# A change to a kernel

A Trainium2 kernel in Tile. Each change is traced through the code before it is run; then its result is given, and at the end why.

## The inputs

From the reference program:

~~~python
D_MODEL = 1024
BATCH = 1
SEQ = 1024
DEPTH = 4
N_MIXERS = 4
EPS = 1e-6
CONV_WIDTH = 1024
CONV_K = 3
FOX_HEADS = 8
FOX_HEAD_DIM = 128
FOX_WIDTH = FOX_HEADS * FOX_HEAD_DIM
Q_BLOCK = 128
GDN_HEADS = 8
GDN_HEAD_DIM = 128
GDN_WIDTH = GDN_HEADS * GDN_HEAD_DIM
GDN_CONV_K = 4
GDN_CHUNK = 64
SWA_HEADS = 16
SWA_KV_HEADS = 4
SWA_GROUP = SWA_HEADS // SWA_KV_HEADS
SWA_HEAD_DIM = 64
SWA_WIDTH = SWA_HEADS * SWA_HEAD_DIM
SWA_KV_WIDTH = SWA_KV_HEADS * SWA_HEAD_DIM
WINDOW = 128
ROPE_THETA = 10000.0
N_CONV_LAYERS = (DEPTH + 3) // 4
N_FOX_LAYERS = (DEPTH + 2) // 4
N_GDN_LAYERS = (DEPTH + 1) // 4
N_SWA_LAYERS = DEPTH // 4
kernel_name = "hybrid_interleaved_mixers"
_drawn_inputs = setup_inputs
def setup_inputs(seed: int = 0) -> dict:
    key = jax.random.key(seed)
    ks = jax.random.split(key, 24)
    f32 = jnp.float32
    D = D_MODEL
    def lin(k, shape):
        return jax.random.normal(k, shape, f32) * (shape[-2] ** -0.5)
    x = jax.random.normal(ks[0], (BATCH, SEQ, D), f32)
    offset = jax.random.randint(ks[1], (BATCH, 1), 0, 1024, dtype=jnp.int32)
    positions = offset + jnp.arange(SEQ, dtype=jnp.int32)[None, :]
    norm_w = 1.0 + 0.1 * jax.random.normal(ks[2], (DEPTH, D), f32)
    final_norm_w = 1.0 + 0.1 * jax.random.normal(ks[3], (D,), f32)
    conv_w_in = lin(ks[4], (N_CONV_LAYERS, D, 4 * CONV_WIDTH))
    conv_w_conv = jax.random.normal(ks[5], (N_CONV_LAYERS, CONV_K, CONV_WIDTH), f32) * (CONV_K ** -0.5)
    conv_w_out = lin(ks[6], (N_CONV_LAYERS, CONV_WIDTH, D))
    fox_w_in = lin(ks[7], (N_FOX_LAYERS, D, 4 * FOX_WIDTH + FOX_HEADS))
    fox_b_f = jax.random.uniform(ks[8], (N_FOX_LAYERS, FOX_HEADS), f32, 1.0, 5.0)
    fox_w_out = lin(ks[9], (N_FOX_LAYERS, FOX_WIDTH, D))
    gdn_w_in = lin(ks[10], (N_GDN_LAYERS, D, 4 * GDN_WIDTH + 2 * GDN_HEADS))
    gdn_w_conv = jax.random.normal(ks[11], (N_GDN_LAYERS, GDN_CONV_K, 3 * GDN_WIDTH), f32) * (GDN_CONV_K ** -0.5)
    gdn_a_log = jnp.log(jax.random.uniform(ks[12], (N_GDN_LAYERS, GDN_HEADS), f32, 1.0, 16.0))
    dt = jnp.exp(jax.random.uniform(ks[13], (N_GDN_LAYERS, GDN_HEADS), f32, math.log(1e-3), math.log(1e-1)))
    gdn_dt_bias = dt + jnp.log(-jnp.expm1(-dt))
    gdn_norm_w = 1.0 + 0.1 * jax.random.normal(ks[14], (N_GDN_LAYERS, GDN_HEAD_DIM), f32)
    gdn_w_out = lin(ks[15], (N_GDN_LAYERS, GDN_WIDTH, D))
    swa_w_in = lin(ks[16], (N_SWA_LAYERS, D, 2 * SWA_WIDTH + 2 * SWA_KV_WIDTH))
    swa_sinks = 0.5 * jax.random.normal(ks[17], (N_SWA_LAYERS, SWA_HEADS), f32)
    swa_w_out = lin(ks[18], (N_SWA_LAYERS, SWA_WIDTH, D))
    return {"x": x, "positions": positions, "norm_w": norm_w, "final_norm_w": final_norm_w,
            "conv_w_in": conv_w_in, "conv_w_conv": conv_w_conv, "conv_w_out": conv_w_out,
            "fox_w_in": fox_w_in, "fox_b_f": fox_b_f, "fox_w_out": fox_w_out,
            "gdn_w_in": gdn_w_in, "gdn_w_conv": gdn_w_conv, "gdn_a_log": gdn_a_log, "gdn_dt_bias": gdn_dt_bias,
            "gdn_norm_w": gdn_norm_w, "gdn_w_out": gdn_w_out,
            "swa_w_in": swa_w_in, "swa_sinks": swa_sinks, "swa_w_out": swa_w_out}
def setup_inputs(seed=0):
    import zlib
    import numpy as np
    out = dict(_drawn_inputs(seed))
    spreads = {}
    factors = {'swa_sinks': 22.402}
    for name, (base, spread) in spreads.items():
        noise = np.random.default_rng([zlib.crc32(name.encode()), seed]).standard_normal(out[name].shape)
        drawn = base * np.exp(spread * noise) if base else spread * noise
        out[name] = __import__('jax').numpy.asarray(drawn.astype(out[name].dtype))
    for name, factor in factors.items():
        out[name] = (out[name] * factor).astype(out[name].dtype)
    return out
~~~

## The kernel

This version passes the check below. Parts that the changes do not touch are left out, as marked.

~~~python
import itertools
import math
from contextlib import ExitStack
import numpy as np
import concourse.bass as bass
import concourse.tile as tile
from concourse import bass_utils, mybir
from concourse.masks import make_identity
from concourse._compat import with_exitstack
F32 = mybir.dt.float32
F32R = mybir.dt.float32r
I32 = mybir.dt.int32
# ... lines 13 to 16 left out
DRAM = bass.MemoryType.DRAM
P = 128
D = 1024
S = 1024
NC_ = D // P
NH = 2
HT = S // NH
EPS = 1e-6
WB = 6
EB = 6
# ... lines 27 to 35 left out
class Core:
    def __init__(self, ctx, tc, a):
# ... lines 38 to 43 left out
        self.wp = ec(tc.tile_pool(name="wp", bufs=1))
        self.wk = ec(tc.tile_pool(name="wk", bufs=1))
        self.small = ec(tc.tile_pool(name="small", bufs=2))
        self.ps = ec(tc.tile_pool(name="ps", bufs=1, space=PSUM))
        self.dram = ec(tc.tile_pool(name="dram", bufs=1, space=DRAM))
        self.hhi = [[self.place("hhi", c, h, F32R) for h in range(NH)] for c in range(NC_)]
        self.hlo = [[self.place("hlo", c, h, F32R) for h in range(NH)] for c in range(NC_)]
        self.Y = [[self.place("y", c, h) for h in range(NH)] for c in range(NC_)]
# ... lines 52 to 62 left out
    def place(self, nm, c, h, dt=F32):
        return self.act.tile([P, HT], dt, name=f"{nm}{c}_{h}")
    def params(self):
# ... lines 66 to 69 left out
        self.pcol, at = {}, 0
        for nm, r in rows:
            src = a[nm].flatten().rearrange("(r p) -> r p", p=P)
            nc.sync.dma_start(out=prow[at:at + r, :], in_=src)
            self.pcol[nm] = at
            at += r
        taps = self.tmp("hf", 2)[:96, :P]
# ... lines 77 to 89 left out
    def col(self, nm, i):
        j = self.pcol[nm] + i
        return self.par[:, j:j + 1]
    def psum(self, tag, bufs=None):
        n = {"pj": 3, "tr": 2}.get(tag, 1) if bufs is None else bufs
        return self.ps.tile([P, 512], F32, name="ps_" + tag, tag=tag, bufs=n)
    def load_w(self, src, cols=P, eng=None, keep=None):
        return [self.load_wk(src[j * 512:(j + 1) * 512, :], cols, eng, None if keep is None else f"{keep}_{j}")
                for j in range(2)]
    def load_wk(self, src, cols, eng=None, keep=None):
        return self.split_w(self.raw_wk(src, cols), cols, eng, keep)
    def raw_wk(self, src, cols):
        raw = self.wp.tile([P, 4, P], F32, name="wraw", bufs=3)
        self.nc.sync.dma_start(out=raw[:, :, :cols], in_=src.rearrange("(c p) n -> p c n", p=P))
        return raw
    def split_w(self, raw, cols, eng=None, keep=None):
        nc = self.nc
        if keep is None:
            hi = self.wp.tile([P, 4, P], F32R, name="whi", bufs=WB)
            lo = self.wp.tile([P, 4, P], F32R, name="wlo", bufs=WB)
        else:
            hi, lo = (self.fin.tile([P, 4, P], F32R, name=f"w{q}{keep}") for q in "hl")
        nc.scalar.copy(hi[:, :, :cols], raw[:, :, :cols])
        (eng or nc.gpsimd).tensor_tensor(lo[:, :, :cols], raw[:, :, :cols], hi[:, :, :cols].bitcast(F32), op=ALU.subtract)
        return hi, lo
    def proj(self, w, half, m=P):
        return finish(self.proj_steps(w, half, m))
    def proj_steps(self, w, half, m=P, ps=None, cs=range(NC_), ts=slice(0, HT)):
        nc = self.nc
        ps = self.psum("pj") if ps is None else ps
        for c in cs:
            hi, lo = w[c // 4]
            hi, lo = hi[:, c % 4, :m], lo[:, c % 4, :m]
            xhi, xlo = self.hhi[c][half][:, ts], self.hlo[c][half][:, ts]
            o = ps[:m, :ts.stop - ts.start]
            nc.tensor.matmul(o, hi, xhi, start=(c == 0), stop=False)
            nc.tensor.matmul(o, hi, xlo, start=False, stop=False)
# ... lines 127 to 151 stand in the diff
            self.nc.sync.dma_start(out=t, in_=src[r * 512:(r + 1) * 512, c0:c0 + P].rearrange("(c p) n -> p c n", p=P))
            return t
        own = lambda: p.tile([P, 4, P], F32, name="wr", bufs=4)
        shared = lambda: self.wp.tile([P, 4, P], F32, name="wraw", bufs=3)
        return [load(own(), 0, a), load(shared(), 1, b), load(own(), 0, b), load(shared(), 1, a)]
    def split_quad(self, p, raws):
        nc = self.nc
        a0, b1, b0, a1 = raws
# ... lines 160 to 163 left out
        nc.vector.tensor_tensor(b0, a0, b0, op=ALU.subtract)
        nc.vector.tensor_tensor(a0, s1, a0, op=ALU.subtract)
# ... lines 166 to 168 left out
        nc.vector.tensor_tensor(a1, a1, a0, op=ALU.subtract)
        yield self.split_w(a1, P)
        yield self.split_w(b1, P)
    def quad_steps(self, p, ws):
        nc = self.nc
        h = lambda cs, half: [(self.hhi[c][half], self.hlo[c][half]) for c in cs]
        lo4, hi4 = range(4), range(4, 8)
        e = lambda: p.tile([P, HT], F32, name="e", bufs=EB)
        def product(ps, x, start, stop):
            whi, wlo = next(ws)
# ... lines 179 to 186 left out
        nc.scalar.copy(p1, X)
        yield None
        Z = self.psum("pj")
        product(Z, self.mix[0], True, True)
        p5 = e()
        nc.scalar.copy(p5, Z)
        yield None
        product(X, self.mix[1], False, True)
        u2 = e()
        nc.scalar.copy(u2, X)
        yield None
        Y = self.psum("pj")
        product(Y, h(hi4, 0), True, True)
        nc.vector.tensor_tensor(p1, Y, p1, op=ALU.add)
        yield 0, p1
        product(X, self.mix[2], False, True)
# ... lines 203 to 209 left out
    def tmp(self, name, bufs=1):
        return self.wk.tile([P, HT], F32, name=name, tag=name, bufs=bufs)
# ... lines 212 to 215 left out
        ps = yield from self.proj_steps(w, half)
        y = self.Y[c][half]
        nc.scalar.activation(y, ps, AF.Tanh, scale=0.5)
        nc.vector.scalar_tensor_tensor(y, y, 1.0, ps, op0=ALU.add, op1=ALU.mult)
    def split_y(self, c, half, eng=None, y=None):
        nc = self.nc
        y = self.Y[c][half] if y is None else y
        nc.scalar.copy(self.hhi[c][half], y)
        (eng or nc.vector).tensor_tensor(self.hlo[c][half], y, self.hhi[c][half].bitcast(F32), op=ALU.subtract)
# ... lines 225 to 231 left out
    def rms_rows(self, rs):
# ... lines 233 to 237 left out
        rb = self.psum("tr")
        nc.tensor.matmul(rb, self.ones, dg[:, :, :], start=True, stop=True)
        return rb
    def norm_half(self, layer, half, rs):
        nc = self.nc
        rb = self.rms_rows(rs)
        for c in range(NC_):
            hf = self.tmp("xr" if c % 2 else "hf", 2)
# ... lines 246 to 248 left out
            eng = nc.gpsimd if c % 2 else nc.vector
            eng.tensor_tensor(self.hlo[c][half], hf, self.hhi[c][half].bitcast(F32), op=ALU.subtract)
    def start(self, layer, wsrc, st):
        nc = self.nc
        x = self.a["x"]
        E = mybir.EngineType
        scratch = itertools.cycle(("t", "e", "e", "e"))
        bufs = {"t": 2, "e": EB}
        xb, raws = [], []
        for b in range(8):
            xb.append(st.tile([P, D], F32, name="xb", bufs=8))
            n = 2 if b == 3 else 1
            for q in range(n):
                qs = slice(q * D // n, (q + 1) * D // n)
                nc.sync.dma_start(out=xb[b][:, qs], in_=x[0, b * P:(b + 1) * P, qs])
            if b == 3:
                prow = self.params()
            for i in {3: (0, 1, 2), 7: (3,)}.get(b, ()) if wsrc else ():
                raws.append(self.raw_wk(wsrc[i // 2][i % 2 * 512:(i % 2 + 1) * 512, :], P))
        self.pre = []
        ssqs, rss, pts = [], [], [{}, {}]
        def stats(half, b, qs, q):
            src = xb[half * 4 + b][:, qs]
            jk = st.tile([P, D], mybir.dt.bfloat16, name="e", bufs=EB)[:, qs]
            ssq = ssqs[half][:, b, q:q + 1]
            if q:
                nc.vector.tensor_tensor_reduce(jk, src, src, 1.0, 0.0, ALU.mult, ALU.add, ssq)
            else:
                nc.scalar.activation(jk, src, AF.Square, accum_out=ssq)
        def turn(half, b, c):
            pt = pts[half][c]
            nc.tensor.transpose(pt[:, b * P:(b + 1) * P], xb[half * 4 + b][:, c * P:(c + 1) * P], self.ident)
        def arrive(half, c):
            if c >= NC_:
# ... lines 283 to 287 left out
            nc.scalar.copy(self.Y[c][half], pts[half][c])
        with self.tc.manual_schedule(engines={E.PE, E.Activation, E.DVE}):
            for half in range(NH):
                ssqs.append(self.small.tile([P, 4, 2], F32, name="ssq"))
            for c, t in enumerate(("sc", "sc", "ov", "pj", "pj", "pj")):
                pts[0][c] = self.psum(t, {"sc": 2}.get(t))
            for b in range(4):
                for q in range(2):
                    stats(0, b, slice(q * 512, (q + 1) * 512), q)
                for c in pts[0]:
                    turn(0, b, c)
            sm = self.small.tile([P, 4], F32, name="sm")
            nc.vector.tensor_tensor(sm, ssqs[0][:, :, 0], ssqs[0][:, :, 1], op=ALU.add)
            rs = self.rstd_from(sm, 4)
# ... lines 302 to 308 stand in the diff
            self.pre.append([self.split_w(raw, P) for raw in raws[2:3]])
            for half in range(NH):
# ... lines 311 to 318 stand in the diff
                        arrive(half, c + (2 if half else AHEAD))
                        lows.append((c, hf))
                    if c:
                        e, hf = lows.pop(0)
                        nc.vector.tensor_tensor(self.hlo[e][half], hf, self.hhi[e][half].bitcast(F32), op=ALU.subtract)
                    if half == 0 and c in (1, 2, 3, 4):
                        stats(1, c - 1, slice(0, D), 0)
                    if half == 0 and c == 4:
                        self.pre[1] += [self.split_w(raw, P) for raw in raws[3:]]
                    if half == 0 and c == 5:
                        rs = self.rstd_from(ssqs[1][:, :, 0], 4)
                    if half == 0 and c == 7:
                        rb = self.rms_rows(rs)
                        self.rb.append(rb)
# ... lines 333 to 335 left out
    def residual(self, c):
        for half in range(NH):
            self.nc.sync.dma_start(out=self.xd[c][half], in_=self.Y[c][half])
    def out_half(self, half, wload, nxt):
        nc = self.nc
        last = nxt is None
        acc = self.tmp("acc")
        ots = {}
        early = []
        for fo in range(0 if half else 3):
            w = wload(fo)
            early.append((w, (yield from self.proj_steps(w, half, cs=range(NC_ - 1)))))
        if early:
            yield 0
        for fo in range(NC_):
            xr = self.tmp("xr", 2)
            nc.sync.dma_start(out=xr, in_=self.xd[fo][half])
            if early:
                w, ps = early.pop(0)
                ps = yield from self.proj_steps(w, half, ps=ps, cs=(NC_ - 1,))
            else:
                w = wload(fo, fo if last and fo > 5 else None)
                if last and fo > 5:
                    self.kept[fo] = w
                ps = yield from self.proj_steps(w, half)
            y = self.Y[fo][half]
            nc.vector.tensor_tensor(y, ps, xr, op=ALU.add)
            if not last:
                nc.sync.dma_start(out=self.xd[fo][half], in_=y)
            if fo == 0:
                nc.scalar.activation(acc, y, AF.Square)
            else:
                sq = self.tmp("hf", 2)
# ... lines 369 to 383 left out
    def out_last(self, wload):
# ... lines 385 to 388 left out
        for qr in range(2):
            ts = slice(qr * 256, (qr + 1) * 256)
            bs = range(2 * qr, 2 * qr + 2)
            acc = self.tmp("acc")[:, 0:256]
            order = [6, 7, 4, 5, 0, 1, 2, 3]
            for i, fo in enumerate(order):
                xr = self.tmp("xr", 2)[:, 0:256]
# ... lines 396 to 399 left out
                ps = yield from self.proj_steps(w[fo], 1, ts=ts)
                if ends:
                    ends.pop(0)()
                y = self.Y[fo][1][:, ts]
                nc.vector.tensor_tensor(y, ps[:, 0:256], xr, op=ALU.add)
                if i == 0:
                    nc.scalar.activation(acc, y, AF.Square)
                else:
                    sq = self.tmp("hf", 2)[:, 0:256]
                    nc.scalar.activation(sq, y, AF.Square)
                    nc.vector.tensor_tensor(acc, acc, sq, op=ALU.add)
                nc.scalar.mul(y, y, self.col("final_norm_w", fo))
# ... lines 412 to 414 left out
            ends.append(lambda acc=acc, rs=rs: rs.append(self.stats(acc, 2)))
            ends.append(lambda bs=bs, rs=rs: self.rows_late(ots, 1, bs, 0, rs[0]))
        for e in ends:
            e()
    def stats(self, acc, n):
        st = self.psum("ov")
        for b in range(n):
            self.nc.tensor.transpose(st[:, b * P:(b + 1) * P], acc[:, b * P:(b + 1) * P], self.ident)
        ss = self.small.tile([P, 4], F32, name="ss")[:, 0:n]
        self.nc.vector.tensor_reduce(ss, st[:, 0:n * P].rearrange("p (b k) -> p b k", k=P), axis=AX.X, op=ALU.add)
        return self.rstd_from(ss, n)
    def rows_early(self, ots, half, bs, q):
        for b in bs:
            ots[b] = self.fin.tile([P, D], F32, name="ot", bufs=6)
            pt = self.out_rows(half, b, q)
            (self.nc.scalar.copy if b % 2 else self.nc.vector.tensor_copy)(ots[b][:, q * 512:(q + 1) * 512], pt)
    def rows_late(self, ots, half, bs, q, rs):
        nc = self.nc
        pts = [self.out_rows(half, b, q) for b in bs]
        for x in (1 - q, q):
            for i, b in enumerate(bs):
# ... lines 436 to 438 left out
                src = pts[i] if x == q else o
                if b % 2:
                    nc.scalar.mul(o, src, r)
                else:
                    nc.vector.tensor_scalar(o, src, r, None, op0=ALU.mult)
                nc.sync.dma_start(out=self.a["out"][0, t0:t0 + P, x * 512:(x + 1) * 512], in_=o)
    def out_rows(self, half, b, q):
        pt = self.psum("tr") if b % 2 else self.psum("sc", 2)
        for c in range(4):
            self.nc.tensor.transpose(pt[:, c * P:(c + 1) * P], self.Y[q * 4 + c][half][:, b * P:(b + 1) * P], self.ident)
        return pt
# ... lines 450 to 470 stand in the diff
            t = p.tile([P, HT], F32, name="t", bufs=2)
            nc.scalar.mul(t, u[:, h * HT:(h + 1) * HT], taps[0])
            nc.vector.scalar_tensor_tensor(t, u[:, 1 + h * HT:1 + (h + 1) * HT], taps[1], t, op0=ALU.mult, op1=ALU.add)
            nc.vector.scalar_tensor_tensor(t, u[:, 2 + h * HT:2 + (h + 1) * HT], taps[2], t, op0=ALU.mult, op1=ALU.add)
            return t, ins
        def new_u():
# ... lines 477 to 510 stand in the diff
            for n, (f, q) in enumerate(quads):
                more = n + 1 < len(quads)
                if more:
                    (ca, cb), c0 = columns(*quads[n + 1])
                    raws = k.raw_quad(p, w_in, ca + c0, cb + c0)
                    nxt = k.split_quad(p, raws)
                if not q:
                    u, cs, ts = new_u(), {}, {}
                def operands():
                    if ready:
                        yield ready.pop(0)
                    yield from ws
                for j, got in enumerate(k.quad_steps(p, operands())):
                    if got is not None:
                        o, t = got
                        h = o % 2
                        if q == 0:
                            if o < 2:
                                cs[h] = t
                            else:
                                cs[2 + h] = t
# ... lines 532 to 538 stand in the diff
                            nc.vector.tensor_tensor(ts[h], ts[h], t, op=ALU.mult)
                        else:
                            sz = t if o == 3 else p.tile([P, HT], F32, name="e", bufs=EB)
                            nc.scalar.activation(sz, t, AF.Silu)
                            cs[h] = sz
                    if not more:
# ... lines 545 to 554 stand in the diff
                if more:
                    ws, ready = nxt, [next(nxt)]
            k.split_y(7, 0)
            for g in range(4):
                k.hhi[g][1], k.hlo[g][1] = (k.place(nm, g, 1, F32R) for nm in ("hhi", "hlo"))
            for g in range(NC_):
                k.split_y(g, 1)
    yield
def layer_fox(k, out):
    nc = k.nc
    w_in = k.a["fox_w_in"][0]
    sc = 1.0 / math.sqrt(128.0)
    wload = lambda j, hd: k.load_w(w_in[:, j * 1024 + hd * P:j * 1024 + (hd + 1) * P])
    with k.tc.tile_pool(name="fx", bufs=1) as p:
        def keys(w, h):
# ... lines 570 to 572 left out
            nc.scalar.copy(hi, ps)
            nc.vector.tensor_tensor(lo, ps, hi.bitcast(F32), op=ALU.subtract)
            return hi, lo
        def queries(w, h):
# ... lines 577 to 580 left out
            nc.vector.scalar_tensor_tensor(lo, ps, -sc, hi.bitcast(F32), op0=ALU.mult, op1=ALU.subtract)
            return hi, lo
        def wvalues(hd):
            w = []
            c0 = 2048 + hd * P
            for j in range(4):
                rows = w_in[j * 256:(j + 1) * 256, :].rearrange("(c p) n -> p c n", p=P)
                if hd:
                    raw = k.wp.tile([P, 2, 256], F32, name="wraw", bufs=3)
                    hi = k.wp.tile([P, 2, 256], F32R, name="whi", bufs=WB)
                    lo = k.wp.tile([P, 2, 256], F32R, name="wlo", bufs=WB)
                else:
                    flat = lambda nm, dt, bufs: p.tile([P, 528], dt, name=nm, bufs=bufs).rearrange("p (c n) -> p c n", n=264)
# ... lines 594 to 597 left out
                nc.sync.dma_start(out=raw[:, :, 0:256], in_=rows[:, :, c0:c0 + 256])
                nc.scalar.copy(hi, raw)
                nc.gpsimd.tensor_tensor(lo, raw, hi.bitcast(F32), op=ALU.subtract)
                w.append((hi, lo))
            return w
        def values(w, b, fl):
            n = 256 if fl is None else 264
# ... lines 605 to 624 left out
        fl, ab, pre = g64("fl"), g64("fab"), g64("fpre")
# ... lines 626 to 649 left out
        for hd in range(8):
# ... lines 651 to 675 left out
            for j in range(4):
# ... lines 677 to 681 left out
                for kk in range(j + 1):
                    pt = k.psum("tr")
                    lastk = kk == j
                    at = 0
                    offs = []
                    for kb in (2 * kk, 2 * kk + 1):
                        off = at
                        for qi in range(2):
                            if kb > 2 * j + qi:
                                continue
                            src = pq[qi][kb // 4][:, (kb % 4) * P:(kb % 4 + 1) * P]
# ... lines 693 to 710 left out
def fox_probs(k, p, i, qs, ks, c_b, c_m):
    nc = k.nc
    qhi, qlo = qs[i // 4]
    qsl = slice((i % 4) * P, (i % 4 + 1) * P)
# ... lines 715 to 721 left out
    for k0 in range(0, n, HT):
        w = min(HT, n - k0)
        khi, klo = ks[k0 // HT]
        ps = k.psum("sc", 2)
# ... lines 726 to 749 left out
def rope_tables(k, p=None):
    nc = k.nc
    tabs = [[k.dram.tile([P, HT], F32, name=f"tab{j}_{h}") for h in range(NH)] for j in range(2)]
# ... lines 753 to 759 left out
    for h in range(NH):
        pi = k.tmp("acc").bitcast(I32)
        nc.sync.dma_start(out=pi, in_=k.a["positions"][0, h * HT:(h + 1) * HT].partition_broadcast(P))
        an = k.tmp("xr", 2)
        nc.vector.tensor_copy(an, pi)
        nc.vector.tensor_scalar(an, an, frq[:, 0:1], None, op0=ALU.mult)
        nn = k.tmp("hf", 2)
# ... lines 767 to 770 left out
        s1 = k.tmp("xr", 2)
# ... lines 772 to 780 left out
def layer_swa(k, out):
    nc = k.nc
    w_in = k.a["swa_w_in"][0]
    with k.tc.tile_pool(name="sw", bufs=1) as p:
        tab = [[p.tile([P, HT], F32, name=f"rt{j}_{h}") for h in range(NH)] for j in range(2)]
        for h in range(NH):
# ... lines 787 to 795 left out
        nc.gpsimd.affine_select(out=band[:, P:], in_=band[:, P:], pattern=[[-1, P]], compare_op=ALU.is_ge,
                                fill=1e30, base=0, channel_multiplier=1)
        def rope(w, h, scale):
            ps = yield from k.proj_steps(w, h)
            a = p.tile([P, HT], F32, name="ra", bufs=2)
            if scale == 1.0:
# ... lines 802 to 808 stand in the diff
            nc.vector.tensor_tensor(b, b, tab[1][h], op=ALU.mult)
            nc.vector.tensor_tensor(a, a, b, op=ALU.add)
            return a
        vv = [p.tile([P, 4, P], F32R, name=f"vv{b}") for b in range(8)]
        def values(half):
            for b in range(4 * half, 4 * half + 4):
                ps = k.psum("pj")[:, :256]
                tok = slice((b % 4) * P, (b % 4 + 1) * P)
                for c in range(NC_):
# ... lines 818 to 821 left out
                    nc.tensor.matmul(ps, xlo, hi, start=False, stop=(c == NC_ - 1))
                pv4 = ps.rearrange("p (v d) -> p v d", d=64)
                nc.scalar.mul(vv[b][:, :, 0:64], pv4, 0.5)
                nc.vector.scalar_tensor_tensor(vv[b][:, :, 64:128], pv4, 0.5, vv[b][:, :, 0:64].bitcast(F32),
                                               op0=ALU.mult, op1=ALU.subtract)
        def keys(w, h):
            ka[h] = yield from rope(w, h, 1.0)
# ... lines 829 to 841 stand in the diff
            a = yield from rope(w, h, -0.125)
            pair = []
            for u in range(2):
                q = p.tile([P, HT], F32R, name="qst", bufs=4)
                src = slice(u * 64, u * 64 + 64)
                hs = slice(odd * 64, odd * 64 + 64)
                ls = slice(64 - odd * 64, 128 - odd * 64)
                nc.scalar.copy(q[hs, :], a[src, :])
# ... lines 850 to 856 stand in the diff
                pair.append(q)
            qs[g, h] = pair
        wload = lambda c0: k.load_w(w_in[:, c0:c0 + P])
        ka, kk, qs, wz = {}, {}, {}, {}
        def window(g):
# ... lines 862 to 884 left out
        for h in range(NH):
# ... lines 886 to 889 left out
        for j in range(4):
            raw = k.wp.tile([P, 2, 256], F32, name="wraw", bufs=3)
            nc.sync.dma_start(out=raw, in_=w_in[j * 256:(j + 1) * 256, 1280:1536].rearrange("(c p) n -> p c n", p=P))
            hi = k.wp.tile([P, 2, 256], F32R, name="whi", bufs=WB)
            lo = k.wp.tile([P, 2, 256], F32R, name="wlo", bufs=WB)
            nc.scalar.copy(hi, raw)
            nc.gpsimd.tensor_tensor(lo, raw, hi.bitcast(F32), op=ALU.subtract)
            wv.append((hi, lo))
        for h in range(NH):
# ... lines 899 to 902 left out
        with k.tc.manual_schedule(engines={mybir.EngineType.PE}):
            blks = {}
            def stage(n):
                if n in blks and next(blks[n], None) == "end":
                    del blks[n]
            def slot(fill, units):
                bud[0] += units
                while bud[0] > 0:
                    if fill is out and held[0]:
                        bud[0] = 0
                        return
                    c = next(fill, None)
                    if not c:
                        held[0], bud[0] = c == 0, 0
                        return c is None
                    bud[0] -= c
            bud, held = [0], [False]
            for n in range(64 + 4):
# ... lines 921 to 927 left out
                for s in range(3):
# ... lines 929 to 931 left out
                    if 52 <= n < 59 and s == 1:
                        k.split_y(n - 52, 0, nc.gpsimd)
                    if s == 2:
                        stage(n - 4)
                        if n == 63:
                            k.split_y(7, 0)
# ... lines 938 to 940 left out
                    elif g == 7:
                        if slot(fill, 85):
                            fill = out
                    elif n < 66:
                        slot(out, 64)
            with k.tc.issue_after(k.mark.ins):
                for c in range(8):
                    k.split_y(c, 1)
# ... lines 949 to 955 stand in the diff
    ps = k.psum("sc", 2).rearrange("p (u n) -> p u n", u=2)
    lg = p.tile([P, HT], F32, name="lg", bufs=3).rearrange("p (u n) -> p u n", u=2)
    st = k.small.tile([P, 4, 2], F32, name="st", bufs=6)
    runs = []
    for kb in kbs:
        if runs and runs[-1][0] == kb // 4:
            runs[-1][2] += P
        else:
            runs.append([kb // 4, (kb % 4) * P, P])
    for u in range(2):
        at = 0
# ... lines 967 to 973 stand in the diff
        nc.vector.tensor_tensor_reduce(lg[:, u, :n], ps[:, u, :n], band[:, 2 * P - n:], 1.0, sk[:, 1, hd:hd + 1],
                                       ALU.add, ALU.min, st[:, 0, u:u + 1])
    for u in range(2):
        nc.scalar.activation(lg[:, u, :n], lg[:, u, :n], AF.Exp, bias=st[:, 0, u:u + 1], scale=-1.0,
                             accum_out=st[:, 1, u:u + 1])
    nc.vector.tensor_tensor(st[:, 2, :], st[:, 0, :], sk[:, 0, 2 * g:2 * g + 2], op=ALU.add)
    nc.scalar.activation(st[:, 2, :], st[:, 2, :], AF.Exp)
    nc.vector.tensor_tensor(st[:, 2, :], st[:, 2, :], st[:, 1, :], op=ALU.add)
    nc.vector.reciprocal(st[:, 3, :], st[:, 2, :])
    nc.gpsimd.tensor_tensor(lg[:, :, :n], lg[:, :, :n], st[:, 3, :].unsqueeze(2).broadcast_to([P, 2, n]), op=ALU.mult)
# ... lines 984 to 988 left out
    hi = p.tile([P, HT], F32R, name="phi", bufs=2)
    lo = p.tile([P, HT], F32R, name="plo", bufs=2)
    nc.scalar.copy(hi[:, :2 * n], pt[:, :2 * n])
    nc.vector.tensor_tensor(lo[:, :2 * n], pt[:, :2 * n], hi[:, :2 * n].bitcast(F32), op=ALU.subtract)
    yield
    ov = k.psum("ov")
    for j, kb in enumerate(kbs):
        for x in (hi, lo):
            nc.tensor.matmul(ov[:, :256], vv[kb][:, kv, :], x[:, j * 256:(j + 1) * 256],
                             start=(j == 0 and x is hi), stop=(j == len(kbs) - 1 and x is lo))
    o = p.tile([P, P], F32, name="o", bufs=3)
    nc.scalar.copy(o[0:64, 0:P], ov[64:128, 0:P])
    k.mark = nc.scalar.copy(o[64:128, 0:P], ov[0:64, P:2 * P])
# ... lines 1002 to 1004 left out
    y = k.Y[g][i // 4][:, qsl]
    nc.vector.tensor_tensor(y, y, o[:, 0:P], op=ALU.mult)
    yield "end"
class Gdn:
    def __init__(self, k, p):
        self.k, self.p = k, p
        nc = self.nc = k.nc
        self.w_in = k.a["gdn_w_in"][0]
        dt = lambda nm: [[k.dram.tile([P, HT], F32, name=f"{nm}{hd}_{h}") for h in range(NH)] for hd in range(8)]
        self.kT_d, self.kd_d, self.E_d = dt("gkT"), dt("gkd"), dt("gE")
        self.LT_d = [[k.dram.tile([4 * 129, P], F32, name=f"gLT{hd}_{h}") for h in range(NH)] for hd in range(8)]
        self.T_d = [[k.dram.tile([P, 32 * 32], F32, name=f"gT{b}_{t}") for t in range(2)] for b in range(2)]
        self.won = p.tile([P, 1], F32, name="won")
        nc.vector.tensor_scalar(self.won, k.col("gdn_norm_w", 0), 0.5, None, op0=ALU.mult)
        self.halo = {}
    def gate_setup(self):
        k, p, nc = self.k, self.p, self.nc
        self.wg = k.load_w(self.w_in[:, 4096:4112], 16)
# ... lines 1023 to 1036 left out
    def gates(self):
# ... lines 1038 to 1040 left out
        for h in range(NH):
            ps = yield from k.proj_steps(self.wg, h, 16)
            lg.append(p.tile([P, HT], F32, name="cv", bufs=2)[0:16])
# ... lines 1044 to 1049 left out
        tmp = p.tile([P, 8, 8, 8], F32, name="qT", bufs=2)
# ... lines 1051 to 1068 left out
        ps = k.psum("tr")
# ... lines 1070 to 1080 left out
        for i, src in enumerate((G, eg)):
# ... lines 1082 to 1087 left out
    def col(self, q, hd, h):
        return self.cols[:, q, hd, h * 4:(h + 1) * 4]
# ... lines 1090 to 1093 left out
    def conv_steps(self, w, grp, h, name, bufs, cut=False):
        k, p, nc = self.k, self.p, self.nc
        ps = yield from k.proj_steps(w, h)
# ... lines 1097 to 1107 left out
        for j, eng in ((2, nc.vector), (1, nc.vector), (0, nc.vector)):
# ... lines 1109 to 1130 left out
    def decay(self, hd, h):
        p, nc = self.p, self.nc
        b4 = lambda t: t.rearrange("p (c d) -> p c d", d=P)
        hs = slice(h * HT, (h + 1) * HT)
# ... lines 1135 to 1140 left out
        for c in range(4):
            cs = slice(c * P, (c + 1) * P)
# ... lines 1143 to 1145 left out
    def keys(self, hd, h, w):
# ... lines 1147 to 1181 left out
        for c in range(4):
            cs = slice(c * P, (c + 1) * P)
# ... lines 1184 to 1192 left out
    def blocks(self, hd, h):
        if hd % 4 == 0 and h == 0:
            self.U = self.p.tile([P, 32, 32], F32, name="sU", bufs=2)
        at = (hd % 4) * 32 + h * 16
        src = self.LT_d[hd][h]
# ... lines 1198 to 1224 left out
        for _ in range(n):
            if next(self.sol[b], 0) == 0:
                break
    def loads(self, hd, h):
# ... lines 1229 to 1236 left out
        for q in range(4):
            qs = slice(32 * q, 32 * q + 32)
            src = [self.T_d[hd // 4][t][base:base + 16, :].rearrange("(c q) (r n) -> q r c n", q=4, n=32)[q] for t in range(2)]
# ... lines 1240 to 1248 left out
        ps = k.psum("pj")
# ... lines 1250 to 1268 left out
        lo, up = slice(0, 64), slice(64, 128)
# ... lines 1270 to 1282 left out
    def prepare(self, hd, h):
        k, p, nc = self.k, self.p, self.nc
        hs = slice(h * HT, (h + 1) * HT)
# ... lines 1286 to 1309 left out
        v = yield from mixed(self.conv_steps(self.w[2], 16 + hd, h, "cv", 2), 0, 2)
# ... lines 1311 to 1320 left out
        for c in range(4):
            cs = slice(c * P, (c + 1) * P)
# ... lines 1323 to 1342 left out
    def scan(self, hd, h):
        k, p, nc = self.k, self.p, self.nc
        kT, TT, qd, sq, QK, vb = self.prep.pop((hd, h))
        st = self.st if h else None
        so = p.tile([P, 4], F32, name="so", bufs=2)
        late = []
        for c in range(4):
            cs = slice(c * P, (c + 1) * P)
# ... lines 1351 to 1395 left out
            st = sn
            yield MORE[2]
        self.st = st
# ... lines 1399 to 1416 left out
def layer_gdn(k, out):
    with k.tc.tile_pool(name="gd", bufs=1) as p:
# ... lines 1419 to 1430 left out
            hi = p.tile([P, 4, P], F32R, name="cv", bufs=2)
# ... lines 1432 to 1435 left out
        raws = []
# ... lines 1437 to 1449 left out
        half = gate(1, 0)
        for _ in range(BEFORE_STATS + BEFORE_NORM + AFTER_NORM - 8):
# ... lines 1452 to 1460 left out
        with k.tc.manual_schedule(engines={E_.PE}):
# ... lines 1462 to 1564 left out
def hybrid(ctx, tc, layers, *aps):
    a = dict(zip(_INS + ["rope_cols", "out"], aps))
    k = Core(ctx, tc, a)
    if layers[0] != 0:
        with tc.tile_pool(name="st", bufs=1) as p:
# ... lines 1570 to 1572 left out
    if 3 in layers and 0 not in layers:
        with tc.tile_pool(name="rt", bufs=1) as p:
            rope_tables(k, p)
    outs, body = [], []
    for i, l in enumerate(layers):
        last = i == len(layers) - 1
# ... lines 1579 to 1587 left out
        with tc.manual_schedule(engines={mybir.EngineType.PE}):
# ... lines 1589 to 1598 left out
    half = 32
# ... lines 1600 to 1602 left out
def kernel(**inputs):
# ... lines 1604 to 1607 left out
    for name in _INS:
        arr = np.ascontiguousarray(inputs[name])
        arrays[f"in_{name}_dram"] = arr
        args.append(nc.dram_tensor(f"in_{name}_dram", arr.shape, mybir.dt.from_np(arr.dtype), kind="ExternalInput").ap())
    cols = rope_cols()
    arrays["rope_cols_dram"] = cols
    args.append(nc.dram_tensor("rope_cols_dram", cols.shape, F32, kind="ExternalInput").ap())
    for i, (shape, dtype) in enumerate(_OUTS):
        args.append(nc.dram_tensor(f"out_{i}_dram", shape, mybir.dt.from_np(np.dtype(dtype)), kind="ExternalOutput").ap())
# ... lines 1617 to 1620 left out
~~~

## The check

Each version is built for the chip and then run in the instruction-level simulator with its race detector on. The run must end, and the outputs must be finite and agree with the reference within bounds. A version can fail by a data race, a semaphore race, a deadlock, NaN or inf, wrong values, a read of memory that it has not written, or a refusal by the build. The simulator fills memory that was never written with NaN and refuses most reads of bytes that still belong to an earlier tile. Tile gives a tile its slot at its first write; tiles of one tag take their slots in the order in which the code first writes them, while other ready work may be reordered; a deadlock over slots is found when the kernel is built.

## Change 1, to the kernel above

~~~diff
--- before.py
+++ after.py
@@ -127,25 +127,42 @@
             nc.tensor.matmul(o, lo, xhi, start=False, stop=(c == NC_ - 1))
             yield 64
         return ps
-    def mixtures(self, p, layer, i):
+    def mixtures(self, p, layer):
         nc = self.nc
-        f = {}
-        for c, half in ((i, 0), (i, 1), (i + 4, 1), (i + 4, 0)):
-            f[c, half] = p.tile([P, HT], F32, name="e", bufs=EB)
-            nc.vector.scalar_tensor_tensor(f[c, half], self.Y[c][half], self.col("norm_w", layer * NC_ + c), self.rb[half],
+        self.mix = [[], [], [], []]
+        m0 = []
+        def first_half(c, t):
+            nc.vector.scalar_tensor_tensor(t, self.Y[c][0], self.col("norm_w", layer * NC_ + c), self.rb[0],
                                            op0=ALU.mult, op1=ALU.mult)
+            return t
+        def keep(m, t, hi, lo):
+            nc.scalar.copy(hi, t)
+            nc.vector.tensor_tensor(lo, t, hi.bitcast(F32), op=ALU.subtract)
+            self.mix[m].append((hi, lo))
+        def wide():
+            w = p.tile([P, D], F32R, name="xb", bufs=8)
+            return w[:, 0:HT], w[:, HT:D]
+        for i in range(4):
+            t = first_half(i, self.tmp("xr" if i % 2 else "hf", 2))
+            nc.vector.tensor_tensor(t, self.last[i], t, op=ALU.subtract)
+            m0.append(t)
+            keep(0, t, *(self.place("y", i, half, F32R) for half in range(NH)))
+            yield
+        for i in range(4):
+            h10 = first_half(i + 4, p.tile([P, HT], F32, name="e", bufs=EB))
+            nc.vector.tensor_tensor(m0[i], self.last[i + 4], m0[i], op=ALU.subtract)
+            keep(1, m0[i], *(self.place("y", i + 4, half, F32R) for half in range(NH)))
+            yield
+            nc.vector.tensor_tensor(h10, h10, m0[i], op=ALU.subtract)
+            keep(3, h10, *wide())
+            yield
+        m2 = []
+        for i in range(4):
+            m2.append(self.tmp("xr" if i % 2 else "hf", 2))
+            nc.vector.tensor_tensor(m2[i], self.last[i + 4], self.last[i], op=ALU.subtract)
         yield
-        h00, h01, h10, h11 = f[i, 0], f[i, 1], f[i + 4, 0], f[i + 4, 1]
-        wide = [p.tile([P, D], F32R, name="xb", bufs=8) for _ in range(2)]
-        homes = [tuple(self.place("y", c, half, F32R) for half in range(NH)) for c in (i + 4, i)]
-        homes += [(w[:, 0:HT], w[:, HT:D]) for w in wide]
-        for j, (out, a, b) in enumerate(((h00, h01, h00), (h01, h11, h01), (h11, h11, h00), (h10, h10, h11))):
-            m = (0, 2, 1, 3)[j]
-            nc.gpsimd.tensor_tensor(out, a, b, op=ALU.subtract)
-            hi, lo = homes[m]
-            nc.scalar.copy(hi, out)
-            nc.vector.tensor_tensor(lo, out, hi.bitcast(F32), op=ALU.subtract)
-            self.mix[m].append((hi, lo))
+        for i in range(4):
+            keep(2, m2[i], *wide())
             yield
     def raw_quad(self, p, src, a, b):
         def load(t, r, c0):
@@ -302,7 +319,7 @@
             self.param_columns(*prow)
             arrive(0, 0)
             rb = self.rms_rows(rs)
-            self.rb = [rb]
+            self.rb, self.last = [rb], {}
             self.pre = [[self.split_w(raw, P, nc.vector) for raw in raws[:2]]]
             for c in range(1, AHEAD):
                 arrive(0, c)
@@ -311,8 +328,13 @@
                 lows = []
                 for c in range(NC_ + 1):
                     if c < NC_:
-                        nm = next(scratch)
-                        hf = st.tile([P, HT], F32, name=nm, bufs=bufs[nm])
+                        if half:
+                            if c % 2 == 0:
+                                wide = st.tile([P, D], F32, name="xb", bufs=8)
+                            hf = self.last[c] = wide[:, c % 2 * HT:(c % 2 + 1) * HT]
+                        else:
+                            nm = next(scratch)
+                            hf = st.tile([P, HT], F32, name=nm, bufs=bufs[nm])
                         nc.vector.scalar_tensor_tensor(
                             hf, self.Y[c][half], self.col("norm_w", layer * NC_ + c), rb, op0=ALU.mult, op1=ALU.mult)
                         nc.scalar.copy(self.hhi[c][half], hf)
@@ -450,21 +472,20 @@
 def layer_conv(k, out):
     nc = k.nc
     w_in = k.a["conv_w_in"][0]
-    yd = [k.dram.tile([P, HT], F32, name=f"yd{c}") for c in range(NC_)]
+    yd = [[k.dram.tile([P, HT], F32, name=f"yd{c}_{h}") for c in range(NC_ - 1)] for h in range(NH)]
     with k.tc.tile_pool(name="cv", bufs=2) as p:
         k.start(0, [w_in[:, j * 1024:j * 1024 + P] for j in (1, 2)], p)
-        k.mix = [[], [], [], []]
         homes = {}
         def finish_y(f, h, a, b):
             if f == 7:
                 y = k.Y[f][h] = k.place("y", f, h)
-            elif h:
+            elif h or f < 2:
                 y = a
             else:
                 y = homes[f] = k.place("hlo" if f > 3 else "hhi", f % 4, 1)
             nc.vector.tensor_tensor(y, a, b, op=ALU.mult)
-            if h and f < 7:
-                nc.sync.dma_start(out=yd[f], in_=y)
+            if y is a:
+                nc.sync.dma_start(out=yd[h][f], in_=y)
         def gated(f, h, v, cc, u):
             taps = [k.col("conv_w_conv", j * NC_ + f) for j in range(3)]
             ins = nc.vector.tensor_tensor(u[:, 2 + h * HT:2 + (h + 1) * HT], v, cc, op=ALU.mult)
@@ -477,34 +498,34 @@
             u = p.tile([P, S + 2], F32, name="u", bufs=1)
             nc.vector.memset(u[:, 0:2], 0.0)
             return u
-        w = {}
-        for n, off in (("c", 1), ("v", 2), ("b", 0), ("z", 3)):
-            c0 = off * 1024
-            w[n] = k.pre.pop(0) if k.pre else k.load_w(w_in[:, c0:c0 + P])
-        raws = k.raw_quad(p, w_in, 1024 + P, 2048 + P)
         for c in (0, 4, 1, 5, 2, 6, 3, 7):
             k.residual(c)
-        u, ts = new_u(), []
-        mixing = itertools.chain(*(k.mixtures(p, 0, i) for i in range(4)))
+        mixing = k.mixtures(p, 0)
         mix = lambda n: [next(mixing, None) for _ in range(n)]
-        for h in range(2):
-            ps = k.proj(w["c"], h)
-            cs = p.tile([P, HT], F32, name="e", bufs=EB)
-            nc.scalar.copy(cs, ps)
-            t, _ = gated(0, h, k.proj(w["v"], h), cs, u)
-            ts.append(t)
-            ps = k.proj(w["b"], h)
-            nc.vector.tensor_tensor(t, ps, t, op=ALU.mult)
-            if h:
-                mix(10)
-        mix(10)
-        with k.tc.manual_schedule(engines={mybir.EngineType.PE}):
+        for f in range(2):
+            w = {}
+            for n, off in (("c", 1), ("v", 2), ("b", 0), ("z", 3)):
+                c0 = off * 1024 + f * P
+                w[n] = k.pre.pop(0) if k.pre else k.load_w(w_in[:, c0:c0 + P])
+            u = new_u()
             for h in range(2):
+                ps = k.proj(w["c"], h)
+                cs = p.tile([P, HT], F32, name="e", bufs=EB)
+                nc.scalar.copy(cs, ps)
+                t, _ = gated(f, h, k.proj(w["v"], h), cs, u)
+                mix(f)
+                ps = k.proj(w["b"], h)
+                nc.vector.tensor_tensor(t, ps, t, op=ALU.mult)
+                mix(2 * f + h)
                 ps = k.proj(w["z"], h)
                 sz = p.tile([P, HT], F32, name="e", bufs=EB)
                 nc.scalar.activation(sz, ps, AF.Silu)
-                finish_y(0, h, ts[h], sz)
-            quads = [(f, q) for f in range(1, NC_) for q in range(2)]
+                finish_y(f, h, t, sz)
+                mix(2 * f + 2 * h)
+        mix(20)
+        raws = k.raw_quad(p, w_in, 1024 + 2 * P, 2048 + 2 * P)
+        with k.tc.manual_schedule(engines={mybir.EngineType.PE}):
+            quads = [(f, q) for f in range(2, NC_) for q in range(2)]
             columns = lambda f, q: ((0, 3072) if q else (1024, 2048), f * P)
             ws = k.split_quad(p, raws)
             ready = [next(ws)]
@@ -532,7 +553,7 @@
                             if o == 2:
                                 for g in range(2):
                                     ts[g], ins = gated(f, g, cs[2 + g], cs[g], u)
-                                    if f == 2 and g == 0:
+                                    if f == 3 and g == 0:
                                         with k.tc.issue_after(ins.ins):
                                             rope_tables(k)
                         elif o < 2:
@@ -545,10 +566,12 @@
                         if j == 2:
                             for g in range(7):
                                 k.Y[g] = [k.place("y", g, h) for h in range(NH)]
-                                nc.sync.dma_start(out=k.Y[g][1], in_=yd[g])
+                                nc.sync.dma_start(out=k.Y[g][1], in_=yd[1][g])
+                            for g in range(2):
+                                nc.sync.dma_start(out=k.Y[g][0], in_=yd[0][g])
                         if j == 3:
-                            for g in range(7):
-                                k.split_y(g, 0, y=homes[g])
+                            for g in (2, 3, 4, 5, 6, 0, 1):
+                                k.split_y(g, 0, y=homes.get(g))
                 if q:
                     for h in (1, 0):
                         finish_y(f, h, ts[h], cs[h])
@@ -802,7 +825,7 @@
                 nc.scalar.copy(a, ps)
             else:
                 nc.scalar.mul(a, ps, scale)
-            b = p.tile([P, HT], F32, name="rb", bufs=1)
+            b = k.tmp("acc")
             for d0, s0 in ((0, 32), (32, 0), (64, 96), (96, 64)):
                 nc.sync.dma_start(out=b[d0:d0 + 32, :], in_=a[s0:s0 + 32, :])
             nc.gpsimd.tensor_tensor(a, a, tab[0][h], op=ALU.mult)
@@ -829,13 +852,14 @@
         def split_keys(m, h):
             a = ka.pop(h)
             kh = [p.tile([P, HT], F32R, name=f"kh{v}_{h}") for v in range(2)]
-            kl = p.tile([P, HT], F32R, name=f"kl_{h}")
+            kl = [p.tile([P, HT], F32R, name=f"kl{v}_{h}") for v in range(2)]
             for u in range(2):
                 src = slice(u * 64, u * 64 + 64)
-                for o in range(2):
-                    eng = nc.scalar.copy if o else nc.vector.tensor_copy
-                    eng(kh[u][o * 64:o * 64 + 64, :], a[src, :])
-                nc.vector.tensor_tensor(kl[src, :], a[src, :], kh[u][src, :].bitcast(F32), op=ALU.subtract)
+                oth = slice(64 - u * 64, 128 - u * 64)
+                nc.vector.tensor_copy(kh[u][src, :], a[src, :])
+                nc.scalar.copy(kh[u][oth, :], a[src, :])
+                nc.vector.tensor_tensor(kl[u][src, :], a[src, :], kh[u][src, :].bitcast(F32), op=ALU.subtract)
+                nc.scalar.copy(kl[u][oth, :], kl[u][src, :].bitcast(F32))
             kk[m, h] = kh, kl
         def queries(w, g, h):
             odd = g // 2 % 2
@@ -850,7 +874,7 @@
                 if u == odd:
                     hsrc = q[hs, :]
                 else:
-                    hr = p.tile([P, HT], F32R, name="hr", bufs=1)
+                    hr = k.wk.tile([P, HT], F32R, name="hf", tag="hf", bufs=2)
                     nc.vector.tensor_copy(hr[src, :], a[src, :])
                     hsrc = hr[src, :]
                 nc.vector.tensor_tensor(q[ls, :], a[src, :], hsrc.bitcast(F32), op=ALU.subtract)
@@ -949,7 +973,6 @@
 def swa_block(k, p, g, i, q, kk, vv, sk, band):
     nc = k.nc
     kv = g // 2
-    hs = slice((kv % 2) * 64, (kv % 2) * 64 + 64)
     qsl = slice((i % 4) * P, (i % 4 + 1) * P)
     kbs = [i - 1, i] if i else [0]
     n = len(kbs) * P
@@ -967,7 +990,7 @@
         for h, k0, w in runs:
             kh, kl = kk[g // 4, h]
             nc.tensor.matmul(ps[:, u, at:at + w], q[u][:, qsl], kh[kv % 2][:, k0:k0 + w], start=True, stop=False)
-            nc.tensor.matmul(ps[:, u, at:at + w], q[u][hs, qsl], kl[hs, k0:k0 + w], start=False, stop=True)
+            nc.tensor.matmul(ps[:, u, at:at + w], q[u][:, qsl], kl[kv % 2][:, k0:k0 + w], start=False, stop=True)
             at += w
     for u in range(2):
         hd = 2 * g + u
~~~

### Trace

1. The hunks, in the diff's order.
 - `mixtures`: one generator over all chunks; it uses tags `hf`, `xr` (2 each), `e` (6), `xb` (8) and slots `y*`, reading `self.last` and `rb[0]`.
 - `start`: adds `self.last`; half 1's `hf` becomes half of a [P, D] `xb` tile.
 - `layer_conv` head: `yd` is now two lists; `finish_y` sends f < 2 through DRAM.
 - `layer_conv` body: f = 0 and 1 are projected directly, c, v, b, z for each half, with all four weights loaded first; tags `whi`, `wlo` (WB = 6), `wraw` (3), `pj` (3). Quads start at f = 2.
 - `rope_tables` moves to f == 3; `Y[0..1][0]` are reloaded and the `split_y` order changes.
 - Sliding-window layer: `rb` becomes `tmp("acc")`, `hr` becomes tag `hf`, `kl` becomes two duplicated tiles, and the second score product contracts 128 partitions.

2. Does `mixtures` still compute the same four differences? Before: m0 = h01 − h00, m2 = h11 − h01, m1 = h11 − m0, m3 = h10 − m1. Now `last[i] - t`, `last[i + 4] - last[i]`, `last[i + 4] - m0[i]`, and `h10 - m0[i]` after `m0[i]` holds m1. They agree, and each `mix[m]` is appended in order i = 0..3.

3. Are the `y` slots free when `place("y", i, half, F32R)` is written? `Y[i][0]` is last read by `first_half(i)` just before, `Y[i][1]` by `start`; the residual DMAs are traced earlier. The second loop reads `Y[i + 4][0]` before it takes y(i+4). At the last quad's j == 2, `mix[0]` and `mix[1]` products are already traced, so new `Y[g]` can follow. This is consistent.

4. Can `xb` with 8 slots run out? Blocks 0..7 fill it. The four `last` tiles need blocks that half 0's transposes have finished with. The four `keep(3, ...)` tiles need blocks released by half 1's transposes. The four `keep(2, ...)` tiles need `last`, whose final reads are in the `m2` loop, traced before the first of them. No cycle there.

5. `m0` holds two `hf` and two `xr`; each `m0[i]` ends with `h10 - m0[i]`, before `m2` takes the same tags. The generator has 4 + 8 + 1 + 4 = 17 yields; calls give 0, 3, 5 and 8 advances for the four (f, h), then `mix(20)` drains the rest. All mixtures are traced before the quads.

6. `finish_y`: f = 0, 1 give `y is a` for both halves and go to `yd[h][f]`; f = 2..6 only for h = 1; f = 7 never. Reloads cover `yd[1][0..6]` and `yd[0][0..1]`, all written earlier. `homes.get(g)` is None only for g = 0, 1, where `Y[g][0]` has just been reloaded. This part closes.

7. Do the weights of the new f loop fit their slots? `load_w` gives two `load_wk`, and each takes one `whi` and one `wlo`. `self.pre` supplies c (tiles 1, 2) and v (tiles 3, 4), split in `start`. The loop then loads b (5, 6) and z (7, 8). WB is 6, so the first write of tile 7, `nc.scalar.copy(hi...)` for z, needs a slot released by c, the earliest user.

8. When is c released? `k.proj(w["c"], h)` runs for h = 0 and for h = 1, and every c tile is read in both. So z's weights can exist only after c's h = 1 matmuls. In the earlier body that was harmless: c, v and b ran for both halves, and `ps = k.proj(w["z"], h)` came only afterwards. Now z at h = 0 is written in the code before c at h = 1.

9. Could the scheduler run c at h = 1 ahead of z at h = 0? This loop stands outside the `manual_schedule` block, so ready PE work may be reordered. The PSUM tag decides. Each `proj` calls `self.psum("pj")`, and the first writes in code order are c0, v0, b0, z0, c1, v1, and so on. Tiles of one tag are first written in code order, so c1's first matmul cannot precede z0's first matmul, even with a `pj` slot free (c0, v0 and b0 are evacuated on their own: scalar copy, `gated`, and the product with `t`).

10. The cycle: z0's first matmul reads z's `whi` tile 7; tile 7 waits for c's tile 1; tile 1 waits for c1's matmuls over chunks 0..3; c1's accumulator waits behind z0's first write in tag `pj`. Nothing outside the ring can free a slot: v and b are also read again at h = 1, behind c1. The same holds for `wlo`, also WB = 6. f = 1 has the same shape, with eight more tiles.

11. Does another allocation lessen the count? The `keep` argument is None here, so tiles do come from `whi`/`wlo` and not `fin`; `raw_quad` comes later. The earlier code also requested eight, so the count is not new; only the order of use is.

12. The sliding-window hunk, briefly. `q[u]` holds hi in one half and lo in the other; `kl[kv % 2]` now carries the same low part in both halves, so the second product adds lo·kl, a more exact score. The halves `src` and `oth` are both written before use. Space: two more `kl` tiles of 2 KiB against `rb` and `hr` removed, net zero. `tmp("acc")` with one slot shares with `out_half`; how the two interleave is in left-out lines.

13. Weighing: the mixtures, the DRAM path and the scores close. The ring in step 10 is met in the first layer on any schedule, and a deadlock over slots is found when the kernel is built. The forecast is a deadlock between z's weight slots and the `pj` order.

Verdict before the run: it deadlocks (chance of passing: 6 in 100).

### Result

The version deadlocked.

~~~text
DeadlockException: Deadlock detected!
Tile u_764 (needed by I-765, InstMemset from kernel.py::499) is waiting for a slot of tag 'u' (without tag= or offset=, a tile's tag is its name) of pool 'cv' (bufs=1); all of that tag's slots are held by u_469.
Tile wr_1224 (needed by I-1225, InstDMACopy from kernel.py::169) is waiting for a slot of tag 'wr' (without tag= or offset=, a tile's tag is its name) of pool 'cv' (bufs=4); all of that tag's slots are held by wr_1061, wr_1065, wr_1075, wr_1079.
Tile acc_1538 (needed by I-1539, InstDMACopy from kernel.py::785) is waiting for a slot of tag 'acc' (without tag= or offset=, a tile's tag is its name) of pool 'wk' (bufs=1); all of that tag's slots are held by acc_1518.
Tile whi_459 (needed by I-461, InstTensorCopy from kernel.py::112) is waiting for a slot of tag 'whi' (without tag= or offset=, a tile's tag is its name) of pool 'wp' (bufs=6); all of that tag's slots are held by whi_271, whi_275, whi_284, whi_327, whi_447, whi_453.
Tile wraw_722 (needed by I-723, InstDMACopy from kernel.py::103) is waiting for a slot of tag 'wraw' (without tag= or offset=, a tile's tag is its name) of pool 'wp' (bufs=3); all of that tag's slots are held by wraw_457, wraw_463, wraw_716.
Tile y4_0_859 (needed by I-861, InstTensorCopy from kernel.py::139) is waiting for a slot of tag 'y4_0' (without tag= or offset=, a tile's tag is its name) of pool 'act' (bufs=1); all of that tag's slots are held by y4_0_115.
Tile y5_0_899 (needed by I-901, InstTensorCopy from kernel.py::139) is waiting for a slot of tag 'y5_0' (without tag= or offset=, a tile's tag is its name) of pool 'act' (bufs=1); all of that tag's slots are held by y5_0_117.
Tile y6_0_967 (needed by I-969, InstTensorCopy from kernel.py::139) is waiting for a slot of tag 'y6_0' (without tag= or offset=, a tile's tag is its name) of pool 'act' (bufs=1); all of that tag's slots are held by y6_0_119.
[cut]
~~~

## Trying a fix

Steps 7 to 10 found it: `whi_459` is z's first high tile, and the six holders of `whi` are the pairs of c, v and b. The repair traces c, v and b for both halves before z; it keeps `WB = 6` and adds no SBUF.

~~~diff
--- before.py
+++ after.py
@@ -508,5 +508,5 @@
                 c0 = off * 1024 + f * P
                 w[n] = k.pre.pop(0) if k.pre else k.load_w(w_in[:, c0:c0 + P])
-            u = new_u()
+            u, ts = new_u(), []
             for h in range(2):
                 ps = k.proj(w["c"], h)
@@ -518,8 +518,10 @@
                 nc.vector.tensor_tensor(t, ps, t, op=ALU.mult)
                 mix(2 * f + h)
+                ts.append(t)
+            for h in range(2):
                 ps = k.proj(w["z"], h)
                 sz = p.tile([P, HT], F32, name="e", bufs=EB)
                 nc.scalar.activation(sz, ps, AF.Silu)
-                finish_y(f, h, t, sz)
+                finish_y(f, h, ts[h], sz)
                 mix(2 * f + 2 * h)
         mix(20)
~~~

Every slot that z or the next f needs is then freed by products traced earlier in tag `pj`. Two `t` tiles live together, which equals that tag's two slots, and the mixture advances still total 16 before `mix(20)`. The main remaining risk is a fault hidden behind this one, above all the single `acc` slot that `rope` now shares with `out_half`, whose interleaving is partly left out. A pass is likely. Chance of passing: 82 in 100.

The patched version passed the check.

The run confirms that tracing z after both halves of c, v and b opens the ring with `WB = 6`; it was made in the simulator, not on a chip. It tested all hunks together, so it proves none alone. The patch cures the fault and gives up z at h = 0 directly after b; both `t` tiles live until z. "Every slot that z or the next f needs" is too wide: `u` is freed by `gated`, and `t` by its store to `yd`.

## Why change 1 failed

The rule that decides the case is stated with the check: tiles of one tag are first written in code order. So an accumulator whose first matmul still waits for an operand's slot holds back every later one of tag `pj`, the one whose matmuls would free that slot included.

Eight weight tiles against six slots were not new. The earlier kernel was protected by running c, v and b for both halves before any `ps = k.proj(w["z"], h)`, so that c's last reads came before z's first accumulator.

On a chip. The build stops while the instructions are being ordered, so no program exists and nothing reaches a chip.

The trace in hindsight. The forecast was right and the cause is the real one. Steps 7 to 10 decided it. The `pj` link is not printed in the part of the message shown; the patched version, which moves only z and the mixture advances behind it and keeps the slot counts, bears it out. At f = 0 no mixture advance stood between z at h = 0 and c at h = 1, so it is the move of z that opens the ring there.

Step 3 is false in "`Y[i][1]` by `start`": `k.residual(c)` reads both halves of `Y` after `k.start` returns, so its DMA is the last reader. The conclusion stands, since `mixtures` begins later. Recounted and correct: 17 yields, advances 0, 3, 5 and 8, and four `kl` tiles against two.

Step 12 left the sharing of `acc` to left-out lines. The patched version keeps `b = k.tmp("acc")`, so the check accepts it.

To carry over. When a change reorders the uses of several weights, count the tiles live at once against the tag's slots. If one tile must wait, see whether at least one tile that holds a slot has its last read free to run without the accumulator that needs the waiting tile, and without any later accumulator of that tag.
